# A change to a kernel

A Trainium2 kernel in raw Bass. Each change is traced through the code before it is run; then its result is given, and at the end why.

## The inputs

From the reference program:

~~~python
D_MODEL = 1024
BATCH = 1
SEQ = 256
DEPTH = 4
CHUNK = 64
N_MIXERS = 3
HEAD_DIM = 64
N_HEADS = D_MODEL // HEAD_DIM
D_FF = -(-8 * D_MODEL // (3 * 256)) * 256
RMS_EPS = 1e-6
ROPE_THETA = 10000.0
RW_DECAY_LORA = max(32, int(round(1.8 * D_MODEL ** 0.5 / 32)) * 32)
RW_AAA_LORA = max(32, int(round(1.8 * D_MODEL ** 0.5 / 32)) * 32)
RW_MV_LORA = max(32, int(round(1.3 * D_MODEL ** 0.5 / 32)) * 32)
RW_GATE_LORA = max(32, int(round(0.6 * D_MODEL ** 0.8 / 32)) * 32)
RW_GN_EPS = HEAD_DIM * 1e-5
SB_QBLOCK = 128
DS_TOPK_MAX = 256
DS_IDX_HEADS = 8
DS_IDX_DIM = 64
DS_QBLOCK = CHUNK
DS_IN_WIDTH = 3 * D_MODEL + DS_IDX_HEADS * DS_IDX_DIM + DS_IDX_DIM + DS_IDX_HEADS
N_RWKV = (DEPTH + 2) // 3
N_SB = (DEPTH + 1) // 3
N_DSA = DEPTH // 3
DEPTH_2 = 2
H_NA = 4
H_DIL = 6
H_GQ = 6
H_GKV = 2
NA_W = H_NA * HEAD_DIM
DIL_W = H_DIL * HEAD_DIM
GQ_W = H_GQ * HEAD_DIM
GKV_W = H_GKV * HEAD_DIM
D_MIX = NA_W + DIL_W + GQ_W
GRID_W = 64
NA_KH_MAX = 8
NA_KW = 16
def setup_inputs(seed=0):
    out = dict(first_inputs(seed))
    for name, value in second_inputs(seed + 1).items():
        if name != "x":
            out[name + "_2"] = value
    return out
def setup_inputs(seed=0):
    import zlib
    import numpy as np
    out = dict(_drawn_inputs(seed))
    spreads = {}
    factors = {'norm_ffn': 2.986,
     'rw_w1': 8.0,
     'rw_w2': 8.0,
     'rw_v0': 45.346,
     'rw_v1': 17.867,
     'rw_k_k': 4.075,
     'rw_ln_w': 5.504,
     'ds_q_norm': 8.0,
     'ds_k_norm': 8.0,
     'q_norm_g_2': 4.538,
     'k_norm_g_2': 4.429,
     'out_norm_g_2': 2.856,
     'norm2_g_2': 3.694,
     'conv_b_2': 5.477,
     'rw_v2': 6.867,
     'rpb_2': 3.196}
    for name, (base, spread) in spreads.items():
        noise = np.random.default_rng([zlib.crc32(name.encode()), seed]).standard_normal(out[name].shape)
        drawn = base * np.exp(spread * noise) if base else spread * noise
        out[name] = jnp.asarray(drawn.astype(out[name].dtype))
    for name, factor in factors.items():
        out[name] = (out[name] * factor).astype(out[name].dtype)
    return out
~~~

## The kernel

This version passes the check below. Parts that the changes do not touch are left out, as marked.

~~~python
import numpy as np
import concourse.bass as bass
from concourse import mybir
from contextlib import ExitStack, contextmanager
D, S, P = 1024, 256, 128
KT = D // P
NT = S // P
NH, HD = 16, 64
F_FF = 2816
FT = F_FF // P
CH = 64
N_SEL, IDX_HEADS = 64, 8
# ... lines 13 to 21 left out
UNITS = {"rwkv": 38, "stick": 32, "dsa": 38, "multi": 32, "ffn": 44}
TAB = {}
_at = 0
# ... lines 25 to 32 stand in the diff
VEC = {}
_at = 0
for _n, _w in ([(f"mix_g{i}", KT) for i in range(6)] + [(f"ffn_g{i}", KT) for i in range(6)]
# ... lines 36 to 44 left out
class Steps:
    def __init__(self, eng, sem):
        self.eng, self.sem, self.n, self.off = eng, sem, 0, 0
    def did(self, ins):
        ins.then_inc(self.sem, 1)
        self.n += 1
    def settle(self):
        self.eng.wait_ge(self.sem, self.off + self.n)
    @contextmanager
    def repeat(self, count, per, first=0):
        with self.eng.Fori(first, first + count) as i:
            before, self.off = self.n, i * per - first * per
            yield i
            assert self.n - before == per, (self.n - before, per)
        self.n, self.off = before + count * per, 0
# ... lines 60 to 83 left out
def build_program(nc, layers, x_in, wa, wd, tab_in, vec_in, na_in, out):
# ... lines 85 to 90 left out
    with ctx:
# ... lines 92 to 94 left out
        hT = sb("hT", [P, KT, S])
        sq = sb("sq", [P, KT, S])
        qkv = sb("qkv", [P, 29, S])
        vtok = sb("vtok", [P, NT, D])
        oT = sb("oT", [P, KT, S])
# ... lines 100 to 102 left out
        tab = sb("tab_sb", [P, TAB_W])
        vec = sb("vec_sb", [P, VEC_W])
        planes = sb("planes", [P, 8, KT * S])
# ... lines 106 to 108 left out
        work = sb("work", [P, 8, S])
# ... lines 110 to 112 left out
        def split(name, shape, offset):
            return nc.alloc_sbuf_tensor_at(name, shape, f32r, offset=offset)
# ... lines 115 to 123 left out
        def T(name):
            a, w = TAB[name]
            return tab[:, a:a + w]
# ... lines 127 to 129 left out
                else vec[:, a + k:a + k + 1]
        B = [ctx.enter_context(nc.psum_tensor(f"bank{i}", [P, 512], f32)) for i in range(8)]
        sems = {}
# ... lines 133 to 148 stand in the diff
        s = sems
        N_CONST = 2
        block = ctx.enter_context(nc.Block())
        def zm_(h):
            return planes[:, 0, (h % 4) * 512:(h % 4) * 512 + 384]
        def ln_(h):
            return planes[:, 2, (h % 2) * 512:(h % 2) * 512 + 384]
        def lg_(h):
            return planes[:, 2, 1024 + (h % 2) * 512:1024 + (h % 2) * 512 + 384]
        def plane(j):
            return planes[:, j, :].rearrange("p (k t) -> p k t", k=KT)
        def norm_bank(m):
            return B[2] if m and plan[m - 1]["kind"] != "ffn" else B[6]
        CC = NT
        kk_, em, kb, bb, gate, bonus = plane(0), plane(3), plane(4), plane(5), plane(6), plane(7)
        kq = planes[:, 1:3, :].rearrange("p a (k c q t) -> p (a k) c q t", k=KT // 2, c=CC, q=2)
        sc = [qkv[:, 8 * c:8 * c + 8, :].rearrange("p a b -> p (a b)").rearrange("p (i n) -> p i n", i=4)
# ... lines 166 to 183 stand in the diff
                pe.wait_ge(s["xm_ready"], 48 * r + 8 * (j + 1))
                project(L, 8 * j, 8, x_split[j])
            def loaded(n):
                pe.wait_ge(a_loaded[(u + n) % 4], 16 * ((u + n) // 4 + 1))
                return ring_a[:, (u + n) % 4, :]
            def low(n, dst, m):
                pe.wait_ge(s["w_lo"], L["us"] + n + 1)
                return product(dst[:, 0:S], w_split[:, (u + n) % 4, :, :], x_split[m])
# ... lines 192 to 198 left out
            pe.wait_ge(s["proj_evac"], L["proj"] + 24)
# ... lines 200 to 216 left out
            for n in range(KT):
# ... lines 218 to 220 left out
                mm(B[n % 4][:, 0:S], T("head_ones"), sq[:, n, :], start=True, stop=True).then_inc(s["kk_sum"], 1)
            for n in range(KT):
                pe.wait_ge(s["rk_ready"], 8 * r + n + 1)
                if n >= 4:
                    pe.wait_ge(s["bonus_ready"], 8 * r + n - 3)
                mm(B[4 + n % 4][:, 0:S], T("head_ones"), hT[:, n, :], start=True, stop=True)\
                    .then_inc(s["rk_sum"], 1)
            pe.wait_ge(s["v_final"], 8 * r + 8)
# ... lines 229 to 231 left out
            pe.wait_ge(s["bonus_ready"], 8 * r + 8)
            for g in range(4):
                if g >= 2:
                    pe.wait_ge(s["kt_ready"], 4 * r + g - 1)
                src = kb if g < 2 else bb
                for i in range(4):
                    last = nc.tensor.transpose(B[2 + g % 2][:, i * P:(i + 1) * P], src[:, 4 * (g % 2) + i, 0:P],
                                               T("ident"))
# ... lines 240 to 328 stand in the diff
                    if n >= 2:
                        pe.wait_ge(s["gn_c"], 8 * r + n - 1)
                    mm(B[n % 2][:, 0:S], T("head_mean"), oT[:, n, :], start=True, stop=True)\
                        .then_inc(s["gn_mu"], 1)
                if n >= 2:
                    m = n - 2
                    pe.wait_ge(s["gn_sq"], 8 * r + m + 1)
                    if m >= 2:
                        pe.wait_ge(s["gn_std"], 8 * r + m - 1)
                    mm(B[2 + m % 2][:, 0:S], T("head_mean"), sq[:, m, :], start=True, stop=True)\
                        .then_inc(s["gn_var"], 1)
            out_proj(L, 30, rw_o_split, skipped=3)
        def rwkv_act(act, L, A, evac, xm_hi, out_split):
# ... lines 342 to 353 left out
            A(work[32:64, 6, :], B[2][32:64, 0:S], ACT.Copy).then_inc(s["lora1_ready"], 1)
            for n in range(KT):
# ... lines 356 to 361 left out
                A(gate[:, n, :], B[p][:, 0:S], ACT.Copy).then_inc(s["lora2_ready"], 1)
            for n in range(KT):
                act.wait_ge(s["kk_raw"], 8 * r + n + 1)
                A(sq[:, n, :], kk_[:, n, :], ACT.Square).then_inc(s["kk_sq"], 1)
            for n in range(KT):
# ... lines 367 to 370 left out
                act.wait_ge(s["mid_ready"], r + 1)
# ... lines 372 to 374 left out
                for c in range(CC):
                    cs = slice(c * P, (c + 1) * P)
                    A(dec[:, n, c, 1:P + 1], oT[:, n, cs], ACT.Exp, scale=-KAPPA,
                      bias=small[:, 2 * n + c:2 * n + c + 1])
                    last = A(em[:, n, cs], oT[:, n, cs], ACT.Exp, scale=KAPPA,
                             bias=small[:, 16 + 2 * n + c:17 + 2 * n + c])
                last.then_inc(s["dec_ready"], 1)
            for g in range(4):
# ... lines 383 to 424 stand in the diff
                    A(sq[:, n, :], oT[:, n, :], ACT.Square).then_inc(s["gn_sq"], 1)
                if n >= 1:
                    m = n - 1
                    act.wait_ge(s["gn_var"], 8 * r + m + 1)
                    if m >= 2:
                        act.wait_ge(s["gn_ready"], 8 * r + m - 1)
                    A(work[:, m % 2, :], B[2 + m % 2][:, 0:S], ACT.Sqrt, bias=T("gn_eps")).then_inc(s["gn_std"], 1)
            out_split(L, 30, rw_o_split, lambda n: act.wait_ge(s["gn_ready"], 8 * r + n + 1))
        def p_of(n):
            return n % 2
        def rwkv_dve(dve, L, v, step, lo, tokens_v, out_split, add_out):
# ... lines 436 to 441 left out
            def mixed(group, i, j):
# ... lines 443 to 447 left out
                v.scalar_tensor_tensor(out=work[:, j, :], in0=sq[:, k, :] if num else sq[:, ds(k, 1), :],
                                       scalar=vec[:, a + k:a + k + 1] if num else vec[:, ds(k + a, 1)],
                                       in1=hT[:, k, :] if num else hT[:, ds(k, 1), :],
                                       op0=ALU.mult, op1=ALU.add).then_inc(s["xm_raw"], 1)
# ... lines 452 to 474 left out
            dve.wait_ge(s["proj_evac"], L["proj"] + 24)
            for n in range(KT):
                K, R, Vt, t = qkv[:, 8 + n, :], qkv[:, n, :], qkv[:, 16 + n, :], work[:, n % 2, :]
                dve.wait_ge(s["lora2_ready"], 8 * r + n + 1)
                if j == 0:
                    v.tensor_copy(v_first[:, n, :], Vt).then_inc(s["v_final"], 1)
                else:
# ... lines 482 to 485 left out
                    v.tensor_tensor(Vt, Vt, work[:, 7, :], ALU.add).then_inc(s["v_final"], 1)
                v.tensor_scalar(kk_[:, n, :], K, V(f"k_k_{j}", n), None, ALU.mult).then_inc(s["kk_raw"], 1)
                step.did(v.tensor_scalar(t, bb[:, n, :], 1.0, V(f"k_a_{j}", n), ALU.subtract, ALU.mult))
                dve.wait_ge(s["kk_raw"], 8 * r + n + 1)
                step.settle()
                step.did(v.scalar_tensor_tensor(out=K, in0=t, scalar=1.0, in1=K, op0=ALU.add, op1=ALU.mult))
                step.did(v.tensor_tensor_scan(oT[:, n, :], T("scan_keep"), kb[:, n, :], 0.0, ALU.mult, ALU.add))
# ... lines 493 to 495 left out
                dve.wait_ge(s["v_final"], 8 * r + n + 1)
            mids = oT[:, :, :].rearrange("p k (c t) -> p (k c) t", c=CC)[:, :, P // 2 - 1:P // 2]
            step.did(v.tensor_scalar(small[:, 0:16].unsqueeze(2), mids, KAPPA, None, ALU.mult))
            v.tensor_scalar(small[:, 16:32].unsqueeze(2), mids, -KAPPA, None, ALU.mult).then_inc(s["mid_ready"], 1)
            for n in range(KT):
# ... lines 501 to 515 left out
                step.settle()
                v.tensor_tensor(bb[:, n, :], bb[:, n, :], em[:, n, :], ALU.mult).then_inc(s["keys_ready"], 1)
            v.tensor_tensor(small[:, 40:48].unsqueeze(2), small[:, 32:40].unsqueeze(2), dec[:, :, 0, P:P + 1],
                            ALU.mult).then_inc(s["factor_ready"], 1)
            for n in range(KT):
                dve.wait_ge(s["rk_sum"], 8 * r + n + 1)
                v.tensor_tensor(bonus[:, n, :], B[4 + n % 4][:, 0:S], qkv[:, 16 + n, :], ALU.mult)\
                    .then_inc(s["bonus_ready"], 1)
# ... lines 524 to 547 stand in the diff
                    v.tensor_tensor(oT[:, n, :], oT[:, n, :], B[n % 2][:, 0:S], ALU.subtract)\
                        .then_inc(s["gn_c"], 1)
                if n >= 2:
                    m = n - 2
                    y, sd = oT[:, m, :], work[:, m % 2, :]
                    dve.wait_ge(s["gn_std"], 8 * r + m + 1)
                    step.did(v.reciprocal(sd, sd))
                    step.settle()
                    step.did(v.tensor_tensor(y, y, sd, ALU.mult))
                    step.settle()
                    step.did(v.tensor_scalar(y, y, V(f"ln_w_{j}", m), V(f"ln_b_{j}", m), ALU.mult, ALU.add))
                    step.settle()
                    step.did(v.tensor_tensor(y, y, bonus[:, m, :], ALU.add))
                    step.settle()
# ... lines 562 to 584 stand in the diff
            sp.dma_start(tab[:, :], tab_in).then_inc(s["const_loaded"], 16)
            sp.dma_start(vec[:, :], vec_in).then_inc(s["const_loaded"], 16)
            def load(L, n, i=0):
# ... lines 588 to 590 left out
                elif u >= 4 or not isinstance(i, int):
# ... lines 592 to 619 left out
            sp.dma_start(out, xT[:, :, :]).then_inc(s["stored"], 16)
            sp.wait_ge(s["stored"], 16)
        @block.tensor
        def _(pe):
# ... lines 624 to 637 left out
            def unit(L, n, i, dst, x, skipped=0):
                pe.wait_ge(s["w_lo"], i * 4 + (L["us"] + n - skipped + 1))
                product(dst, w_split[:, (L["u"] + n) % 4, :, :], x).then_inc(s["a_used"], 1)
            def ffn(L):
# ... lines 642 to 645 left out
                def down(i, q, first=False, final=False):
                    pe.wait_ge(s["act_ready"], i * 2 + (FT * f + q + 1))
# ... lines 648 to 667 left out
            def project(L, first, count, x):
                with pe.Fori(0, count // 4) as i:
                    for j in range(4):
                        pe.wait_ge(s["proj_evac"], i * 4 + (L["proj"] + first + j - 3))
                        unit(L, first + j, i, B[4 + (first + j) % 4][:, 0:S], x)
            def project_one(L, n):
                pe.wait_ge(s["proj_evac"], L["proj"] + n - 3)
                unit(L, n, 0, B[4 + n % 4][:, 0:S], h_split)
            def transpose_v(L, dst_done=True):
                for g in range(4):
                    if g >= 2:
                        pe.wait_ge(s["vtok_ready"], L["vt"] + g - 1)
# ... lines 680 to 691 left out
            def stick(L):
# ... lines 693 to 697 left out
                def z(h):
                    po, t = HD * (h % 2), h // 2
# ... lines 700 to 713 left out
                def pv(h):
                    po, t = HD * (h % 2), h // 2
# ... lines 716 to 745 left out
            def softmax_heads(L):
                H, O = L["heads"], L["pairs"]
                def scores(h):
                    po, t = HD * (h % 2), h // 2
                    if h >= 2:
                        pe.wait_ge(s["sm_ready"], H + h - 1)
                    for qt in range(NT):
                        last = mm(B[h % 2][:, qt * S:(qt + 1) * S], qkv[po:po + HD, t, qt * P:(qt + 1) * P],
                                  qkv[po:po + HD, 8 + t, :], start=True, stop=True)
                    last.then_inc(s["s_done"], 1)
# ... lines 756 to 765 left out
                def pv(h):
                    po, t = HD * (h % 2), h // 2
# ... lines 768 to 782 left out
            def dsa(L):
# ... lines 784 to 803 left out
                for i in range(IDX_HEADS):
                    po, t = HD * (i % 2), 24 + i // 2
# ... lines 806 to 851 left out
        def _(act):
            A = nc.scalar.activation
            step = Steps(act, s["act_step"])
# ... lines 855 to 935 left out
            def stick(L):
# ... lines 937 to 958 left out
                def pair(t):
# ... lines 960 to 983 left out
            def softmax_heads(L):
# ... lines 985 to 999 left out
                def pair(t):
# ... lines 1001 to 1009 left out
            def dsa(L):
# ... lines 1011 to 1018 left out
                A(small[:, 16:32], B[5][:, 0:16], ACT.Copy,
                  scale=IDX_HEADS ** -0.5 * HD ** -0.5).then_inc(s["proj_evac"], 1)
# ... lines 1021 to 1041 left out
            def multi(L):
# ... lines 1043 to 1057 left out
                for seg, (a, b) in enumerate(SEGMENTS):
                    act.wait_ge(s["on_sum"], 3 * r + seg + 1)
                    A(work[:, seg, :], B[6 + seg % 2][:, S:2 * S], ACT.Sqrt, bias=T("eps"),
                      scale=1.0 / ((b - a) * P)).then_inc(s["on_std"], 1)
# ... lines 1062 to 1067 left out
        def _(dve):
            v = nc.vector
            step = Steps(dve, s["dve_step"])
# ... lines 1071 to 1188 left out
            def norm_rope(L, n, row, gained, rope):
# ... lines 1190 to 1192 left out
                dst = qkv[:, row, :]
# ... lines 1194 to 1208 left out
                else:
                    step.settle()
                    v.tensor_tensor(dst, x, r, ALU.mult).then_inc(s["qk_ready"], 1)
                dve.wait_ge(s["qk_ready"], g + 1)
            def softmax_heads(L, bias):
                H = L["heads"]
                def shifted(h):
# ... lines 1216 to 1219 left out
                    bb = bias(h)
                    if bb is None:
                        v.tensor_scalar(sm, B[h % 2][:, :], HD ** -0.5, None, ALU.mult).then_inc(s["sm_ready"], 1)
                    else:
                        v.scalar_tensor_tensor(out=sm, in0=B[h % 2][:, :], scalar=HD ** -0.5, in1=bb,
                                               op0=ALU.mult, op1=ALU.add).then_inc(s["sm_ready"], 1)
                    dve.wait_ge(s["sm_ready"], H + h + 1)
                    v.tensor_reduce(small[:, 2 * (h % 2):2 * (h % 2) + 2], sm.rearrange("p (a b) -> p a b", a=NT),
                                    AX.X, ALU.max, negate=True).then_inc(s["nmx_ready"], 1)
# ... lines 1229 to 1242 left out
            def dsa(L):
# ... lines 1244 to 1249 left out
                sc = planes[:, 4, 0:512]
# ... lines 1251 to 1277 left out
            def multi(L):
# ... lines 1279 to 1292 left out
                for seg, (a, b) in enumerate(SEGMENTS):
# ... lines 1294 to 1296 left out
                    for n in range(a, b):
                        v.scalar_tensor_tensor(out=oT[:, n, :], in0=oT[:, n, :], scalar=V(f"out_g{L['idx']}", n),
# ... lines 1299 to 1302 left out
            for L in plan:
                norm(L, f"ffn_g{L['idx']}" if L["kind"] == "ffn" else f"mix_g{MIXER_GAIN[L['kind'], L['idx']]}")
                dict(ffn=ffn, stick=stick, dsa=dsa, multi=multi,
# ... lines 1306 to 1316 stand in the diff
SEGMENTS = [(0, 2), (2, 5), (5, 8)]
MIXER_GAIN = {("rwkv", 0): 0, ("stick", 0): 1, ("dsa", 0): 2, ("rwkv", 1): 3, ("multi", 0): 4, ("multi", 1): 5}
def constants():
    t = np.zeros((P, TAB_W), np.float32)
    def put(name, a):
        o, w = TAB[name]
        t[:, o:o + w] = a
# ... lines 1324 to 1341 left out
    def inv(theta, dim):
        f = np.float32
        return (f(theta) ** (-np.arange(0, dim, 2, dtype=f) / f(dim))).astype(f)
    half = np.arange(32, dtype=np.float32) / np.float32(32)
# ... lines 1346 to 1359 left out
    put("stick_neg", np.where(ok, 0.0, NEG))
    qq = (np.arange(NT)[None, :, None] * P + i[:, None, None])
    vis = q[None, None, :] < (qq // CH + 1) * CH
    put("visible", np.where(vis, 0.0, NEG).reshape(P, -1))
    delta = np.abs(q[None, None, :] - qq)
    count = sum(((delta % dd == 0) & (delta // dd <= (w // 2) // dd)).astype(np.int64)
                for w, dd in ((128, 1), (512, 4), (2048, 16)))
# ... lines 1367 to 1383 stand in the diff
def blocks(w):
    w = np.asarray(w)
    n = w.shape[1] // P
    return w.reshape(KT, P, n, P).transpose(2, 1, 0, 3).reshape(n, P, KT * P)
def padded(w, n):
    return np.concatenate([w, np.zeros((w.shape[0], n - w.shape[1]), w.dtype)], 1)
def layout(layers, I):
    A, Dn = [], []
# ... lines 1392 to 1427 left out
    def put(name, a):
        o, w = VEC[name]
        vec[:, o:o + w] = a
# ... lines 1431 to 1475 left out
~~~

## The check

Each version is built for the chip and then run in the instruction-level simulator with its race detector on. The run must end, and the outputs must be finite and agree with the reference within bounds. A version can fail by a data race, a semaphore race, a deadlock, NaN or inf, wrong values, a read of memory that it has not written, or a refusal by the build. The simulator fills memory that was never written with NaN and refuses most reads of bytes that still belong to an earlier tile.

## Change 1, to the kernel above

~~~diff
--- before.py
+++ after.py
@@ -25,8 +25,9 @@
 for _n, _w in [("ident", P), ("ones", P), ("tri", P), ("head_ones", P), ("head_mean", P),
                ("rot0", P), ("rot1", P), ("rot2", P), ("cos0", S), ("sin0", S), ("cos1", S), ("sin1", S),
                ("cos2", S), ("sin2", S), ("stick_neg", 3 * P), ("visible", 2 * S), ("dilated", 2 * S),
-               ("scan_keep", S), ("rw_mask", 4 * P), ("eps", 1), ("gn_eps", 1), ("pair_neg", P),
-               ("pair_neg_t", P)] + [(f"level{i}", P) for i in range(1, 7)]:
+               ("scan_keep", S), ("rw_mask", 3 * P), ("eps", 1), ("gn_eps", 1), ("same32", P),
+               ("place64", 64), ("eye32", 32)] + [(f"level{i}", P) for i in range(7)] \
+        + [(f"narrow{i}", 32 if i < 5 else 64) for i in range(6)]:
     TAB[_n] = (_at, _w)
     _at += _w
 TAB_W = _at
@@ -133,16 +134,16 @@
         class _S:
             pass
         for n in ("const_loaded x_loaded x_added sq_ready ssum_ready std_ready h_ready a_used d_used silu_ready "
-                  "act_ready conv_ready dve_step act_step pool_step proj_evac vtok_done vtok_ready stored "
+                  "act_ready conv_ready dve_step act_step proj_evac vtok_done vtok_ready stored "
                   "z_done zm_ready ln_ready sp_ready cum_done lg_ready p_ready pv_done ot_evac "
                   "s_done sm_ready nmx_ready e_ready pn_ready t_done pt_ready "
                   "nr_in nr_mm nr_std qk_ready idx_mm idx_relu idx_added wi_mm wi_ready sel_ready na_loaded "
                   "on_sq on_sum on_std on_ready "
                   "xx_ready xm_ready lora1_mm lora1_ready lora2_mm lora2_ready kk_sq kk_sum kk_std kk_done "
                   "cs_ready dec_ready rk_ready rk_sum keys_ready kt_mm kt_ready factor_ready score_mm score_ready "
-                  "inv_init lx_mm q_ready xn_mm xn_ready rhs_mm rhs_ready u_mm u_ready st_mm st_ready y_mm y_ready "
+                  "at_mm lt_ready x_wide xt_ready lx_mm q_ready xn_mm xn_ready rhs_mm rhs_ready u_mm u_ready st_mm st_ready y_mm y_ready "
                   "w_hi w_lo dn_hi dn_lo h_raw h_hi act_raw act_hi xm_raw xm_hi o_raw o_hi o_ready "
-                  "gn_mu gn_c gn_sq gn_var gn_std gn_ready kk_raw v_final bonus_ready mid_ready x_init").split():
+                  "gn_mu gn_c gn_sq gn_var gn_std gn_ready kk_raw v_final bonus_ready mid_ready").split():
             sems[n] = ctx.enter_context(nc.semaphore(n))
         a_loaded = [ctx.enter_context(nc.semaphore(f"a_loaded{i}")) for i in range(4)]
         d_loaded = [ctx.enter_context(nc.semaphore(f"d_loaded{i}")) for i in range(2)]
@@ -166,18 +167,33 @@
               for c in range(CC)]
         inv = [qkv[:, 16:24, :].rearrange("p a b -> p (a b)").rearrange("p (m i n) -> p m i n", m=4, i=4),
                planes[:, 3, :].rearrange("p (m i n) -> p m i n", m=4, i=4)]
-        X, XT, Q, LT = range(4)
+        LT, LT32, LT64, Q = range(4)
+        more = [hT[:, :, :].rearrange("p a b -> p (a b)"), planes[:, 0, :]]
+        wide = [m[:, 0:1024].rearrange("p (m i n) -> p m i n", m=2, i=4) for m in more]
+        XT, X = range(2)
+        qn = [m[:, 1024:1280] for m in more]
+        xn32 = [m[:, 1280:1536].rearrange("p (m i n) -> p m i n", m=2, i=4) for m in more]
+        xn64 = [m[:, 1536:2048].rearrange("p (m i n) -> p m i n", m=2, i=4) for m in more]
         sqf = sq[:, :, :].rearrange("p a b -> p (a b)")
         def lane(t, n):
             return t[:, n, :] if isinstance(n, int) else t[:, ds(n, 1), :]
         def heads_of(g):
             return [(i, 4 * g + i, 2 * g + i // 2, HD * (i % 2)) for i in range(4)]
+        def own(t, w):
+            return t.unsqueeze(2).broadcast_to([P, 4, P // w, w])
+        def block_mask(name, w, width=P):
+            a, _ = TAB[name]
+            return tab[:, a:a + width].rearrange("p (b j) -> p b j", j=w).unsqueeze(1)\
+                .broadcast_to([P, 4, width // w, w])
+        def blocked(t, w):
+            return t.rearrange("p i (b j) -> p i b j", j=w)
+        def width(lv):
+            return 32 if lv < 5 else 64 if lv == 5 else P
+        def step_no(G, lv, c):
+            return (7 * G + lv) * 2 + c + 1
         def four(name):
             a, w = TAB[name]
             return tab[:, a:a + w].unsqueeze(1).broadcast_to([P, 4, P])
-        def two(name):
-            a, w = TAB[name]
-            return tab[:, a:a + w].unsqueeze(1).broadcast_to([P, 2, P])
         def rwkv_pe(pe, L, product, project, transpose_v, out_proj):
             mm, u, r = nc.tensor.matmul, L["u"], L["rw"]
             for j in range(3):
@@ -240,89 +256,135 @@
                 last.then_inc(s["kt_mm"], 1)
             pe.wait_ge(s["vtok_ready"], L["vt"] + 4)
             pe.wait_ge(s["kt_ready"], 4 * r + 4)
-            for g in range(4):
+            def first_step(g):
                 G = 4 * r + g
-                if g:
+                for c in range(CC):
+                    if g:
+                        pe.wait_ge(s["xn_ready"], step_no(G - 1, 6, c))
+                    for i, h, n, po in heads_of(g):
+                        last = mm(B[c + 2 * (i % 2)][:, (i // 2) * P:(i // 2 + 1) * P], bb[po:po + HD, n, c * P:(c + 1) * P],
+                                  kq[po:po + HD, n, c, 0, :], start=True, stop=True)
+                    last.then_inc(s["at_mm"], 1)
+            def level_product(g, lv):
+                G, w = 4 * r + g, width(lv)
+                for c in range(CC):
+                    if lv == 0:
+                        pe.wait_ge(s["lt_ready"], 2 * G + c + 1)
+                    elif lv < 5:
+                        pe.wait_ge(s["xn_ready"], step_no(G, lv - 1, c))
+                    else:
+                        pe.wait_ge(s["x_wide"], 4 * G + 2 * (lv - 5) + c + 1)
+                    for i in range(4):
+                        x = T("eye32") if lv == 0 else xn32[c][:, 0, i, :] if lv < 5 else \
+                            xn64[c][:, 0, i, :] if lv == 5 else wide[c][:, X, i, :]
+                        last = mm(B[c][:, i * w:(i + 1) * w], inv[c][:, (LT32, LT64, LT)[max(0, lv - 4)], i, :], x,
+                                  start=True, stop=True)
+                    last.then_inc(s["lx_mm"], 1)
+            def level_update(g, lv):
+                G, w = 4 * r + g, width(lv)
+                for c in range(CC):
+                    pe.wait_ge(s["q_ready"], step_no(G, lv, c))
+                    if lv:
+                        pe.wait_ge(s["xt_ready"], 6 * 2 * G + 2 * (lv - 1) + c + 1)
+                    if lv == 0:
+                        mm(B[2 + c][:, 0:4 * w], T("ident"), qn[c][:, 0:4 * w], start=True, stop=True)
+                    elif lv < 6:
+                        for i in range(4):
+                            mm(B[2 + c][:, i * w:(i + 1) * w], wide[c][:, XT, i, :], qn[c][:, i * w:(i + 1) * w],
+                               start=True, stop=True)
+                    o = 4 * w if lv < 6 else 0
+                    for i in range(4):
+                        x = T("eye32") if lv == 0 else xn32[c][:, 1, i, :] if lv < 5 else \
+                            xn64[c][:, 1, i, :] if lv == 5 else wide[c][:, XT, i, :]
+                        last = mm(B[2 + c][:, o + i * w:o + (i + 1) * w], inv[c][:, Q, i, :], x,
+                                  start=True, stop=True)
+                    last.then_inc(s["xn_mm"], 1)
+            def scores(g, c, half):
+                G = 4 * r + g
+                for i, h, n, po in heads_of(g)[2 * half:2 * half + 2]:
+                    k = 8 * G + 4 * c + i
+                    if c or half:
+                        pe.wait_ge(s["score_ready"], k - 1)
+                    b, cs = B[6 + i % 2], slice(c * P, (c + 1) * P)
+                    mm(b[:, 0:S], kb[po:po + HD, n, cs], kq[po:po + HD, n, c, :, :].rearrange("p q t -> p (q t)"),
+                       start=True, stop=True)
+                    mm(b[:, S:S + P], bb[po:po + HD, n, cs], kq[po:po + HD, n, c, 1, :],
+                       start=True, stop=True).then_inc(s["score_mm"], 1)
+            def right(g, c):
+                G = 4 * r + g
+                pe.wait_ge(s["score_ready"], 8 * G + 4 * c + 4)
+                if c:
+                    pe.wait_ge(s["st_ready"], G + 1)
+                    pe.wait_ge(s["y_ready"], 2 * G + 1)
+                elif g:
                     pe.wait_ge(s["y_ready"], 2 * G)
-                for c in range(CC):
-                    cs = slice(c * P, (c + 1) * P)
-                    for i, h, n, po in heads_of(g):
-                        if c:
-                            pe.wait_ge(s["score_ready"], 8 * G + i + 1)
-                        q = kq[po:po + HD, n, c, :, :].rearrange("p q t -> p (q t)")
-                        mm(B[i][:, 0:S], kb[po:po + HD, n, cs], q, start=True, stop=True)
-                        mm(B[i][:, S:2 * S], bb[po:po + HD, n, cs], q, start=True, stop=True)
-                        o = (i // 2) * P
-                        mm(B[6 - 2 * c + i % 2][:, o:o + P], kq[po:po + HD, n, c, 0, :], bb[po:po + HD, n, cs],
-                           start=True, stop=True).then_inc(s["score_mm"], 1)
-                for lv in range(1, 7):
-                    for c in range(CC):
-                        if lv == 1:
-                            pe.wait_ge(s["inv_init"], 2 * G + c + 1)
-                            if c == 0:
-                                pe.wait_ge(s["score_ready"], 8 * G + 8)
-                        else:
-                            pe.wait_ge(s["xn_ready"], (6 * G + lv - 2) * 2 + c + 1)
-                        for i in range(4):
-                            last = mm(B[c][:, i * P:(i + 1) * P], inv[c][:, LT, i, :], inv[c][:, X, i, :],
-                                      start=True, stop=True)
-                        last.then_inc(s["lx_mm"], 1)
-                    for c in range(CC):
-                        pe.wait_ge(s["q_ready"], (6 * G + lv - 1) * 2 + c + 1)
-                        if lv < 6:
-                            for i in range(4):
-                                mm(B[2 + c][:, i * P:(i + 1) * P], inv[c][:, XT, i, :], inv[c][:, Q, i, :],
-                                   start=True, stop=True)
-                        for i in range(4):
-                            last = mm(B[4 + c][:, i * P:(i + 1) * P], inv[c][:, Q, i, :], inv[c][:, XT, i, :],
-                                      start=True, stop=True)
-                        last.then_inc(s["xn_mm"], 1)
-                def right(c):
-                    for i, h, n, po in heads_of(g):
-                        b = B[6 + i % 2][:, c * P + (i // 2) * HD:c * P + (i // 2 + 1) * HD]
-                        last = mm(b, sc[c][:, i, 0:P], vtok[:, c, h * HD:(h + 1) * HD], start=True, stop=(c == 0))
-                        if c:
-                            o = (i // 2) * HD
-                            last = mm(b, kq[po:po + HD, n, 1, 0, :], work[po:po + HD, 4, o:o + HD],
-                                      start=False, stop=True)
-                    last.then_inc(s["rhs_mm"], 1)
-                def solve(c):
-                    pe.wait_ge(s["xn_ready"], (6 * G + 5) * 2 + c + 1)
-                    pe.wait_ge(s["rhs_ready"], 2 * G + c + 1)
-                    for i, h, n, po in heads_of(g):
-                        o = (i % 2) * P + (i // 2) * HD
-                        last = mm(B[c][:, i * HD:(i + 1) * HD], inv[c][:, XT, i, :], work[:, c, o:o + HD],
-                                  start=True, stop=True)
-                    last.then_inc(s["u_mm"], 1)
-                def outputs(c):
-                    pe.wait_ge(s["u_ready"], 2 * G + c + 1)
-                    for i, h, n, po in heads_of(g):
-                        o = c * S + (i // 2) * P
-                        b = B[2 + i % 2][po:po + HD, o:o + P]
-                        mm(b, vtok[:, c, h * HD:(h + 1) * HD], sc[c][:, i, P:2 * P], start=True, stop=False)
-                        last = mm(b, work[:, 2 + c, i * HD:(i + 1) * HD], sc[c][:, i, 3 * P:4 * P],
-                                  start=False, stop=(c == 0))
-                        if c:
-                            last = mm(b, work[po:po + HD, 4, (i // 2) * HD:(i // 2 + 1) * HD],
-                                      kq[po:po + HD, n, 1, 1, :], start=False, stop=True)
-                    last.then_inc(s["y_mm"], 1)
-                right(0)
-                solve(0)
+                for i, h, n, po in heads_of(g):
+                    b = B[4 + i % 2][:, c * P + (i // 2) * HD:c * P + (i // 2 + 1) * HD]
+                    last = mm(b, sc[c][:, i, 0:P], vtok[:, c, h * HD:(h + 1) * HD], start=True, stop=(c == 0))
+                    if c:
+                        o = (i // 2) * HD
+                        last = mm(b, kq[po:po + HD, n, 1, 0, :], work[po:po + HD, 4, o:o + HD],
+                                  start=False, stop=True)
+                last.then_inc(s["rhs_mm"], 1)
+            def solve(g, c):
+                G = 4 * r + g
+                pe.wait_ge(s["rhs_ready"], 2 * G + c + 1)
+                if c == 0:
+                    pe.wait_ge(s["score_ready"], 8 * G + 8)
+                for i, h, n, po in heads_of(g):
+                    o = (i % 2) * P + (i // 2) * HD
+                    last = mm(B[6][:, c * S + i * HD:c * S + (i + 1) * HD], sc[c][:, i, 3 * P:4 * P],
+                              work[:, c, o:o + HD], start=True, stop=True)
+                last.then_inc(s["u_mm"], 1)
+            def state(g):
+                G = 4 * r + g
                 pe.wait_ge(s["u_ready"], 2 * G + 1)
                 for i, h, n, po in heads_of(g):
-                    b = B[4][po:po + HD, (i // 2) * HD:(i // 2 + 1) * HD]
+                    b = B[7][po:po + HD, (i // 2) * HD:(i // 2 + 1) * HD]
                     mm(b, sqf[:, n * P + po:n * P + po + HD], vtok[:, 0, h * HD:(h + 1) * HD],
                        start=True, stop=False)
                     last = mm(b, sqf[:, D + n * P + po:D + n * P + po + HD],
                               work[:, 2, i * HD:(i + 1) * HD], start=False, stop=True)
                 last.then_inc(s["st_mm"], 1)
-                outputs(0)
-                pe.wait_ge(s["st_ready"], G + 1)
-                pe.wait_ge(s["rhs_ready"], 2 * G + 1)
-                right(1)
-                solve(1)
-                pe.wait_ge(s["y_ready"], 2 * G + 1)
-                outputs(1)
+            def outputs(g, c):
+                G = 4 * r + g
+                pe.wait_ge(s["u_ready"], 2 * G + c + 1)
+                for i, h, n, po in heads_of(g):
+                    b = B[4 + i % 2][po:po + HD, S + (i // 2) * P:S + (i // 2 + 1) * P]
+                    mm(b, vtok[:, c, h * HD:(h + 1) * HD], sc[c][:, i, P:2 * P], start=True, stop=False)
+                    last = mm(b, work[:, 2 + c, i * HD:(i + 1) * HD], sc[c][:, i, 2 * P:3 * P],
+                              start=False, stop=(c == 0))
+                    if c:
+                        last = mm(b, work[po:po + HD, 4, (i // 2) * HD:(i // 2 + 1) * HD],
+                                  kq[po:po + HD, n, 1, 1, :], start=False, stop=True)
+                last.then_inc(s["y_mm"], 1)
+            for g in range(5):
+                if g < 4:
+                    first_step(g)
+                if g >= 2:
+                    outputs(g - 2, 1)
+                if g:
+                    scores(g - 1, 0, 0)
+                for lv in range(7):
+                    if g < 4:
+                        level_product(g, lv)
+                    if g:
+                        if lv in (0, 1, 2):
+                            scores(g - 1, (lv + 1) // 2, (lv + 1) % 2)
+                        if lv == 2:
+                            right(g - 1, 0)
+                        if lv == 3:
+                            solve(g - 1, 0)
+                        if lv == 4:
+                            state(g - 1)
+                            outputs(g - 1, 0)
+                        if lv == 5:
+                            right(g - 1, 1)
+                        if lv == 6:
+                            solve(g - 1, 1)
+                    if g < 4:
+                        level_update(g, lv)
+            outputs(3, 1)
             pe.wait_ge(s["y_ready"], 8 * r + 8)
             for n in range(KT + 2):
                 if n < KT:
@@ -383,42 +445,58 @@
                 act.wait_ge(s["kt_mm"], 4 * r + g + 1)
                 A(sqf[:, g * 512:(g + 1) * 512], B[2 + g % 2][:, :], ACT.Copy).then_inc(s["kt_ready"], 1)
             act.wait_ge(s["dec_ready"], 8 * r + 8)
-            for g in range(4):
+            def level_copy(g, lv):
                 G = 4 * r + g
-                for lv in range(1, 7):
-                    for c in range(CC):
-                        act.wait_ge(s["xn_mm"], (6 * G + lv - 1) * 2 + c + 1)
-                        if lv < 6:
-                            A(inv[c][:, X, :, :].rearrange("p i n -> p (i n)"), B[2 + c][:, :], ACT.Copy)
-                        A(inv[c][:, XT, :, :].rearrange("p i n -> p (i n)"), B[4 + c][:, :], ACT.Copy)\
-                            .then_inc(s["xn_ready"], 1)
-                def copy_rhs(c):
-                    act.wait_ge(s["rhs_mm"], 2 * G + c + 1)
-                    A(work[:, c, 0:P], B[6][:, c * P:(c + 1) * P], ACT.Copy)
-                    A(work[:, c, P:2 * P], B[7][:, c * P:(c + 1) * P], ACT.Copy).then_inc(s["rhs_ready"], 1)
-                def copy_u(c):
-                    act.wait_ge(s["u_mm"], 2 * G + c + 1)
-                    A(work[:, 2 + c, :], B[c][:, 0:S], ACT.Copy, scale=-1.0).then_inc(s["u_ready"], 1)
-                def copy_y(c):
-                    act.wait_ge(s["y_mm"], 2 * G + c + 1)
-                    for p in range(2):
-                        po = HD * p
-                        last = A(oT[po:po + HD, 2 * g:2 * g + 2, c * P:(c + 1) * P],
-                                 B[2 + p][po:po + HD, c * S:(c + 1) * S].rearrange("p (a b) -> p a b", a=2),
-                                 ACT.Copy)
-                    last.then_inc(s["y_ready"], 1)
-                copy_rhs(0)
-                copy_u(0)
-                act.wait_ge(s["st_mm"], G + 1)
-                act.wait_ge(s["factor_ready"], r + 1)
+                for c in range(CC):
+                    act.wait_ge(s["xn_mm"], step_no(G, lv, c))
+                    if lv < 5:
+                        dst, src = more[c][:, 1280:1536], B[2 + c][:, 0:S]
+                    elif lv == 5:
+                        dst, src = more[c][:, 1536:2048], B[2 + c][:, :]
+                    else:
+                        dst, src = sc[c][:, :, 3 * P:4 * P], B[2 + c][:, :].rearrange("p (i n) -> p i n", i=4)
+                    A(dst, src, ACT.Copy).then_inc(s["xn_ready"], 1)
+            def copy_rhs(g, c):
+                act.wait_ge(s["rhs_mm"], 8 * r + 2 * g + c + 1)
+                A(work[:, c, 0:P], B[4][:, c * P:(c + 1) * P], ACT.Copy)
+                A(work[:, c, P:2 * P], B[5][:, c * P:(c + 1) * P], ACT.Copy).then_inc(s["rhs_ready"], 1)
+            def copy_u(g, c):
+                act.wait_ge(s["u_mm"], 8 * r + 2 * g + c + 1)
+                A(work[:, 2 + c, :], B[6][:, c * S:(c + 1) * S], ACT.Copy, scale=-1.0).then_inc(s["u_ready"], 1)
+            def copy_y(g, c):
+                act.wait_ge(s["y_mm"], 8 * r + 2 * g + c + 1)
+                for p in range(2):
+                    po = HD * p
+                    last = A(oT[po:po + HD, 2 * g:2 * g + 2, c * P:(c + 1) * P],
+                             B[4 + p][po:po + HD, S:2 * S].rearrange("p (a b) -> p a b", a=2), ACT.Copy)
+                last.then_inc(s["y_ready"], 1)
+            def copy_state(g):
+                act.wait_ge(s["st_mm"], 4 * r + g + 1)
+                if g == 0:
+                    act.wait_ge(s["factor_ready"], r + 1)
                 for t in range(2):
-                    last = A(work[:, 4, t * HD:(t + 1) * HD], B[4][:, t * HD:(t + 1) * HD], ACT.Copy,
+                    last = A(work[:, 4, t * HD:(t + 1) * HD], B[7][:, t * HD:(t + 1) * HD], ACT.Copy,
                              scale=small[:, 40 + 2 * g + t:41 + 2 * g + t])
                 last.then_inc(s["st_ready"], 1)
-                copy_y(0)
-                copy_rhs(1)
-                copy_u(1)
-                copy_y(1)
+            for g in range(5):
+                if g >= 2:
+                    copy_y(g - 2, 1)
+                for lv in range(7):
+                    if g:
+                        if lv == 2:
+                            copy_rhs(g - 1, 0)
+                        if lv == 3:
+                            copy_u(g - 1, 0)
+                        if lv == 4:
+                            copy_state(g - 1)
+                            copy_y(g - 1, 0)
+                        if lv == 5:
+                            copy_rhs(g - 1, 1)
+                        if lv == 6:
+                            copy_u(g - 1, 1)
+                    if g < 4:
+                        level_copy(g, lv)
+            copy_y(3, 1)
             for n in range(KT + 1):
                 if n < KT:
                     act.wait_ge(s["gn_c"], 8 * r + n + 1)
@@ -524,24 +602,65 @@
             tokens_v(L)
             dve.wait_ge(s["keys_ready"], 8 * r + 8)
             dve.wait_ge(s["bonus_ready"], 8 * r + 8)
-            for g in range(4):
+            def first_masks(g):
+                for c in range(CC):
+                    G = 4 * r + g
+                    dve.wait_ge(s["at_mm"], 2 * G + c + 1)
+                    a = TAB["rw_mask"][0]
+                    lt = inv[c][:, LT, :, :]
+                    for p in range(2):
+                        step.did(v.tensor_tensor(lt[:, p::2, :], B[c + 2 * p][:, 0:S].rearrange("p (i n) -> p i n", i=2),
+                                                 tab[:, a:a + P].unsqueeze(1).broadcast_to([P, 2, P]), ALU.mult))
+                    step.settle()
+                    step.did(v.tensor_tensor(lt, lt, four("ident"), ALU.add))
+                    step.settle()
+                    v.tensor_tensor(inv[c][:, LT32, :, :], lt, four("same32"), ALU.mult).then_inc(s["lt_ready"], 1)
+            def factor(g, lv):
+                G, w = 4 * r + g, width(lv)
+                for c in range(CC):
+                    dve.wait_ge(s["lx_mm"], step_no(G, lv, c))
+                    src = B[c][:, 0:4 * w].rearrange("p (i n) -> p i n", i=4)
+                    if lv < 6:
+                        a = TAB[f"narrow{lv}"][0]
+                        step.did(v.tensor_tensor(qn[c][:, 0:4 * w].rearrange("p (i n) -> p i n", i=4), src,
+                                                 tab[:, a:a + w].unsqueeze(1).broadcast_to([P, 4, w]), ALU.mult))
+                        step.settle()
+                    v.tensor_tensor(blocked(inv[c][:, Q, :, :], w), own(src, w), block_mask(f"level{lv}", w),
+                                    ALU.mult).then_inc(s["q_ready"], 1)
+            def widen(g, lv):
                 G = 4 * r + g
+                for c in range(CC):
+                    if lv == 4:
+                        dve.wait_ge(s["xn_ready"], step_no(G, lv, c))
+                        for m in range(2):
+                            last = v.tensor_tensor(blocked(xn64[c][:, m, :, :], 32),
+                                                   xn32[c][:, m, :, :].unsqueeze(2).broadcast_to([P, 4, 2, 32]),
+                                                   block_mask("place64", 32, 64), ALU.mult)
+                        last.then_inc(s["x_wide"], 1)
+                    if lv == 5:
+                        dve.wait_ge(s["xn_ready"], step_no(G, lv, c))
+                        v.tensor_tensor(blocked(wide[c][:, X, :, :], 64), own(xn64[c][:, 0, :, :], 64),
+                                        block_mask("head_ones", 64), ALU.mult).then_inc(s["x_wide"], 1)
+            def score_masks(g, c, half):
+                G = 4 * r + g
+                for i in (2 * half, 2 * half + 1):
+                    dve.wait_ge(s["score_mm"], 8 * G + 4 * c + i + 1)
+                    if g and not half:
+                        dve.wait_ge(s["y_mm"], 2 * G - 1 + c)
+                    v.tensor_tensor(sc[c][:, i, 0:3 * P], B[6 + i % 2][:, 0:3 * P], T("rw_mask"), ALU.mult)\
+                        .then_inc(s["score_ready"], 1)
+            for g in range(5):
+                if g < 4:
+                    first_masks(g)
                 if g:
-                    dve.wait_ge(s["y_mm"], 2 * G)
-                for c in range(CC):
-                    for i in range(4):
-                        dve.wait_ge(s["score_mm"], 8 * G + 4 * c + i + 1)
-                        v.tensor_tensor(sc[c][:, i, :], B[i][:, :], T("rw_mask"), ALU.mult)\
-                            .then_inc(s["score_ready"], 1)
-                    for p in range(2):
-                        v.tensor_tensor(inv[c][:, X, p::2, :],
-                                        B[6 - 2 * c + p][:, 0:S].rearrange("p (a b) -> p a b", a=2),
-                                        two("pair_neg"), ALU.mult).then_inc(s["x_init"], 1)
-                for lv in range(1, 7):
-                    for c in range(CC):
-                        dve.wait_ge(s["lx_mm"], (6 * G + lv - 1) * 2 + c + 1)
-                        v.tensor_tensor(inv[c][:, Q, :, :], B[c][:, :].rearrange("p (i n) -> p i n", i=4),
-                                        four(f"level{lv}"), ALU.mult).then_inc(s["q_ready"], 1)
+                    score_masks(g - 1, 0, 0)
+                for lv in range(7):
+                    if g < 4:
+                        factor(g, lv)
+                    if g and lv < 3:
+                        score_masks(g - 1, (lv + 1) // 2, (lv + 1) % 2)
+                    if g < 4:
+                        widen(g, lv)
             for n in range(KT + 2):
                 if n < KT:
                     dve.wait_ge(s["gn_mu"], 8 * r + n + 1)
@@ -562,23 +681,21 @@
                     v.tensor_tensor(y, y, gate[:, m, :], ALU.mult).then_inc(s["gn_ready"], 1)
             out_split(L, 30, rw_o_split, skipped=3)
             add_out(L, 30, skipped=3)
-        def rwkv_pool(pool, L, pstep):
+        def rwkv_pool(pool, L):
             r = L["rw"]
             g_ = nc.gpsimd
             for g in range(4):
                 G = 4 * r + g
-                for c in range(CC):
-                    m = inv[c]
-                    pool.wait_ge(s["score_ready"], 8 * G + 4 * c + 4)
-                    a2t = sc[c][:, :, 2 * P:3 * P]
-                    pstep.did(g_.tensor_tensor(m[:, XT, :, :], a2t, four("pair_neg_t"), ALU.mult))
-                    pstep.did(g_.tensor_tensor(m[:, LT, :, :], a2t, four("ident"), ALU.add))
-                    pstep.settle()
-                    pstep.did(g_.tensor_tensor(m[:, XT, :, :], m[:, XT, :, :], four("ident"), ALU.add))
-                    pool.wait_ge(s["x_init"], 4 * G + 2 * c + 2)
-                    pstep.settle()
-                    g_.tensor_tensor(m[:, X, :, :], m[:, X, :, :], four("ident"), ALU.add)\
-                        .then_inc(s["inv_init"], 1)
+                for lv in range(6):
+                    for c in range(CC):
+                        pool.wait_ge(s["xn_ready"], step_no(G, lv, c))
+                        w = width(lv)
+                        src = (xn32 if lv < 5 else xn64)[c][:, 1, :, :]
+                        g_.tensor_tensor(blocked(wide[c][:, XT, :, :], w), own(src, w),
+                                         block_mask("same32" if lv < 5 else "head_ones", w), ALU.mult)\
+                            .then_inc(s["xt_ready"], 1)
+                        if lv == 2:
+                            g_.tensor_tensor(inv[c][:, LT64, :, :], inv[c][:, LT, :, :], four("head_ones"), ALU.mult)
         @block.sync
         def _(sp):
             sp.dma_start(xT[:, :, :], x_in).then_inc(s["x_loaded"], 16)
@@ -1306,11 +1423,10 @@
                      rwkv=lambda L: rwkv_dve(dve, L, v, step, lo, tokens_v, out_split, add_out))[L["kind"]](L)
         @block.gpsimd
         def _(pool):
-            pstep = Steps(pool, s["pool_step"])
             pool.wait_ge(s["const_loaded"], 16 * N_CONST)
             for L in plan:
                 if L["kind"] == "rwkv":
-                    rwkv_pool(pool, L, pstep)
+                    rwkv_pool(pool, L)
                 if L["kind"] == "multi":
                     pool.wait_ge(s["h_ready"], 8 * (L["hs"] + 1))
                     pool.dma_start(planes[:, 5, :], na_in[L["idx"], :, :]).then_inc(s["na_loaded"], 16)
@@ -1367,17 +1483,21 @@
     put("dilated", np.where(count > 0, np.log(np.maximum(count, 1)), NEG).reshape(P, -1))
     put("scan_keep", np.where(q % P == 0, 0.0, 1.0)[None, :])
     strict, incl = i[:, None] < i[None, :], i[:, None] <= i[None, :]
-    put("rw_mask", np.concatenate([strict, incl, strict, incl], 1))
+    put("rw_mask", np.concatenate([strict, incl, incl], 1))
     put("eps", EPS)
     put("gn_eps", GN_EPS)
-    pair = (i[:, None] // 2 == i[None, :] // 2) & (i[:, None] > i[None, :])
-    put("pair_neg", -1.0 * pair)
-    put("pair_neg_t", -1.0 * pair.T)
-    for lv in range(1, 7):
+    put("same32", i[:, None] // 32 == i[None, :] // 32)
+    put("place64", np.arange(64)[None, :] // 32 == (i[:, None] // 32) % 2)
+    put("eye32", i[:, None] % 32 == np.arange(32)[None, :])
+    for lv in range(7):
         n = 1 << lv
         blk = ((i[:, None] // (2 * n) == i[None, :] // (2 * n)) & ((i[:, None] // n) % 2 == 1)
                & ((i[None, :] // n) % 2 == 0))
-        put(f"level{lv}", np.eye(P) - blk)
+        full = np.eye(P) - blk
+        put(f"level{lv}", full)
+        if lv < 6:
+            w = 32 if lv < 5 else 64
+            put(f"narrow{lv}", np.take_along_axis(full, i[:, None] // w * w + np.arange(w)[None, :], 1))
     return t
 def cols(vv):
     return np.asarray(vv).reshape(-1, P).T
~~~

### Trace

1. The hunks in order.
   - TAB: `rw_mask` shrinks to 3P. The pair masks go. `same32`, `place64`, `eye32`, `level0` and `narrow0..5` come.
   - Semaphores: `pool_step`, `inv_init` and `x_init` go. `at_mm`, `lt_ready`, `x_wide` and `xt_ready` come.
   - Views: inv slots become LT, LT32, LT64, Q. `wide`, `qn`, `xn32` and `xn64` lie in hT (c=0) and planes 0 (c=1).
   - PE: `first_step`, seven levels, and group g-1's scores, right, solve, state and outputs woven in. Banks 0-3 serve the inverse, 4/5 rhs and y, 6/7 scores, 6 also u, 7 also state.
   - ACT: `level_copy` and the copies of group g-1.
   - DVE: `first_masks`, `factor`, `widen`, `score_masks`.
   - Pool: widens XT and builds LT64.
   - Constants: the matching arrays.

2. Table and views. The columns change by -128-256+128+64+32+128+224 = +192, or 768 B per partition. In `more`, 0:1024 is `wide` (2·4·128), 1024:1280 `qn` (4·64), 1280:1536 `xn32` (2·4·32) and 1536:2048 `xn64` (2·4·64). These are disjoint and fill 2048 = KT·S exactly. The new masks lie inside `tab`, whose loading is awaited through `const_loaded`; Pool prints that wait itself.

3. Is the compact algebra the same inverse? `first_step` gives at[s,t], masked s<t, plus identity, so `LT` used as lhsT multiplies by L. Level 0 has LT32ᵀ·eye32, the compact L. `narrow0` yields Q compact, and the identity matmul copies it as X. Qᵀ·eye32 gives XT. For levels 1 to 4, wide XTᵀ·qn is X·Q in 32 columns. Level 4 has n=16, whose pairs stay inside 32. `place64` sets a 32-block at (p//32)%2. Level 5 uses LT64 and 64 columns. Level 6 uses LT, wide X and wide XT. Index 0 of `xn32`/`xn64` is X and index 1 is XT, while `wide` has XT=0 and X=1; each reader uses its own order. The output offset `o = 4*w` gives 128 for levels 0-4 (ACT reads 0:256), 256 at level 5 (ACT reads 512) and 0 at level 6. Values agree.

4. Counts. `step_no` is (7G+lv)·2+c+1: lx, q, xn_mm and xn_ready each rise 14 per group. Group 0 level 0 gives 1 and 2; G=1 level 3 gives 21 and 22; G=7 level 6 ends at 112. `xt_ready` rises 12 per group, and level lv awaits 12G+2(lv-1)+c+1, the previous level's widening. `x_wide` rises 4: level 5 awaits 4G+c+1, level 6 awaits 4G+2+c+1. Producers match in the order lv, then c.

5. LT64 has no increment: `g_.tensor_tensor(inv[c][:, LT64, :, :], ...)`. Can level 5 read it early? Pool issues it at lv 2, before both lv 3 widenings. PE passes `level_update(g, 4)` only after `xt_ready` reaches 12G+7 and 12G+8, both later Pool instructions. The Trainium skill's GPSIMD page says a core starts N+1 only after its share of N, and an instruction completes when all eight cores are done. So the lv 3 increment implies LT64 has landed. Its input LT is rewritten by DVE only after `at_mm` of G+1, behind `xn_ready` of level 6. Closed.

6. Are compact buffers overwritten under a reader? ACT's copy at lv awaits `xn_mm(lv)`. PE reached that after `xt_ready(lv-1)`, so Pool has read the old `xn32`. Pool rewrites wide XT after `xn_ready(lv)`, which follows PE's read. At level 4 DVE reads `xn32` and writes `xn64`, and PE awaits `x_wide` before ACT's level 5 copy can follow. DVE rewrites Q and qn after `lx_mm(lv)`, which stands behind update lv-1 in PE order; the TensorE page states that matmuls complete in program order. No open pair.

7. Banks 0-3. `first_step(g)` for c writes B[c] and B[c+2], awaiting level 6 of the previous group for that c. The product at lv 0 awaits `lt_ready`, after DVE read both. Later products await `xn_ready` or `x_wide`, each behind DVE's read of B[c] and ACT's of B[2+c]. With K=64, row half i%2 selects different banks, so row tiles do not share one. In group 0, `kt_ready` clears banks 2 and 3.

8. Banks 4-7. `right(0)` writes columns 0:128 of 4/5, `right(1)` 128:256 and outputs 256:512. `right(1)` awaits y(0) and state copied; `outputs(g-1, 1)` follows `rhs_ready` in `solve`; `right(0)` of the next group awaits `y_ready` 2G. `solve(0)` awaits `score_ready` 8G+8 before B[6]; `solve(1)` follows the u(0) copy through `outputs(0)`. Next scores follow `outputs(g-2, 1)`, which awaited u(1). B[7] state is copied before `right(1)` proceeds. Score k awaits k-1, exactly the mask of score k-2 on that bank. Each accumulation pair is issued back to back, so no second start clears an open group.

9. XT in sc columns 3P:4P is written by ACT at level 6. `solve(g-1, 1)` precedes `level_update(g, 6)`, so the old XT has been read. At g=4 `first_step` is skipped; does `solve(3, 0)` await the last XT? It awaits `rhs_ready`, raised by `copy_rhs(3, 0)`, which ACT issues after `level_copy(3, 6)`; ACT is strict FIFO. Closed. `score_masks` rewrites 0:3P after `y_mm` 2G-1+c, exactly `outputs(G-1, c)`. Consumers moved consistently: strict at 0:P, v mask at P:2P, u mask at 2P:3P.

10. Deadlock across queues, iteration g=1. PE: first_step, scores(0,0,0), product 0, scores(0,0,1), update 0. DVE: first_masks, score_masks(0,0,0), factor 0, score_masks(0,0,1). Each wait points to earlier work. At lv 2 PE issues right before update 2, and ACT copies rhs before level 2. At lv 3 `solve(0)` needs the masks that DVE issues after factor 2, ahead of factor 3. At lv 4 state, copy_state, outputs(0) and copy_y agree. At lv 5 and 6 rhs(1) and u(1) agree. At g=4 the group 3 work remains, after `outputs(2, 1)` and its copy, and the PE, ACT and DVE queues run it.

11. Does reusing hT or planes 0 harm a live value? hT's printed last reader is the `rk_sum` matmul, and kk_'s printed readers come before the keys. DVE awaits `keys_ready` and `bonus_ready`, and PE's first step follows `bonus_ready` 8r+8 and `kt_ready`. Whether a `split` tensor overlays them is in lines left out. Legality: Pool takes only SBUF operands, DVE has one PSUM input, and patterns have three free dimensions.

12. Forecast: no fault stands. The riskiest access is LT64, written without its own increment; the `xt_ready` wait of `level_update(g, 4)` covers it. The remaining doubt is hidden aliasing and builder rules, so a pass is expected.

Verdict before the run: it passes the check (chance of passing: 84 in 100).

### Result

The version passed the check.

## Why change 1 passed

A near version failed with a data race:

~~~text
PsumBankConflict: PSUM bank conflict (core 0): Activation READ(bank2) and the earlier DVE READ(bank2) both use PSUM bank 2, partitions 0-31, and nothing orders them: the earlier instruction is DVE instruction #300 and engine Activation is only synchronized with DVE instructions through #297.
Prior Instruction I-15269 : DVE TensorTensor wait:S[xn_mm]>=11 out=[dt.float32@hT_set+512:[[2048, 128], [1, 512]]] in=[dt.float32@bank2_set:[[512, 128], [64, 4], [0, 2], [1, 64]], dt.float32@tab_sb_set+384:[[5954, 128], [0, 4], [1, 128]]] op=AluOpType.mult  update:S[x_wide]++1
[cut]
~~~

From that version to this one:

~~~diff
--- before.py
+++ after.py
@@ -316,4 +316,7 @@
                 if c:
                     pe.wait_ge(s["st_ready"], G + 1)
+                    pe.wait_ge(s["y_ready"], 2 * G + 1)
+                elif g:
+                    pe.wait_ge(s["y_ready"], 2 * G)
                 for i, h, n, po in heads_of(g):
                     b = B[4 + i % 2][:, c * P + (i // 2) * HD:c * P + (i // 2 + 1) * HD]
@@ -327,4 +330,6 @@
                 G = 4 * r + g
                 pe.wait_ge(s["rhs_ready"], 2 * G + c + 1)
+                if c == 0:
+                    pe.wait_ge(s["score_ready"], 8 * G + 8)
                 for i, h, n, po in heads_of(g):
                     o = (i % 2) * P + (i // 2) * HD
@@ -345,6 +350,4 @@
                 G = 4 * r + g
                 pe.wait_ge(s["u_ready"], 2 * G + c + 1)
-                if c:
-                    pe.wait_ge(s["y_ready"], 2 * G + 1)
                 for i, h, n, po in heads_of(g):
                     b = B[4 + i % 2][po:po + HD, S + (i // 2) * P:S + (i // 2 + 1) * P]
@@ -450,5 +453,5 @@
                         dst, src = more[c][:, 1280:1536], B[2 + c][:, 0:S]
                     elif lv == 5:
-                        dst, src = more[c][:, 1792:2048], B[2 + c][:, S:2 * S]
+                        dst, src = more[c][:, 1536:2048], B[2 + c][:, :]
                     else:
                         dst, src = sc[c][:, :, 3 * P:4 * P], B[2 + c][:, :].rearrange("p (i n) -> p i n", i=4)
@@ -636,7 +639,6 @@
                         last.then_inc(s["x_wide"], 1)
                     if lv == 5:
-                        dve.wait_ge(s["xn_mm"], step_no(G, lv, c))
-                        v.tensor_tensor(blocked(wide[c][:, X, :, :], 64),
-                                        own(B[2 + c][:, 0:S].rearrange("p (i n) -> p i n", i=4), 64),
+                        dve.wait_ge(s["xn_ready"], step_no(G, lv, c))
+                        v.tensor_tensor(blocked(wide[c][:, X, :, :], 64), own(xn64[c][:, 0, :, :], 64),
                                         block_mask("head_ones", 64), ALU.mult).then_inc(s["x_wide"], 1)
             def score_masks(g, c, half):
~~~

The place most easily broken is bank 2 (and 3) at level 5, where X and XT together fill the bank and two engines want them. Here only ACT reads it: `dst, src = more[c][:, 1536:2048], B[2 + c][:, :]`. DVE then takes X from SBUF, `own(xn64[c][:, 0, :, :], 64)`, behind `dve.wait_ge(s["xn_ready"], step_no(G, lv, c))`, which ACT raises after its copy.

The near version had DVE wait on `xn_mm`, the same semaphore that releases ACT's copy, and read `B[2 + c][:, 0:S]` while ACT read `B[2 + c][:, S:2 * S]`. The message's DVE instruction I-15269 waits for xn_mm>=11, which is `step_no(0, 5, 0)`, and writes hT+512, wide X of c=0. The message names the engine Activation, but its instruction is cut; among the level copies only the level 5 copy fits, since DVE had already waited for `xn_ready` of level 4 and the level 6 copy stands behind `x_wide`.

The deciding rule comes from the message and the Trainium skill's PSUM page: two engines may not use one bank in one quadrant at once, reads against reads included, even at disjoint columns. The new dependence is also live: PE's level 6 product waits for `x_wide`, and the next group's `first_step` for `xn_ready` of level 6, so nothing overwrites the bank early.

The trace in hindsight. The forecast was right. 

Step 7 carried bank 2, the one that the near version's message names. It places the later products behind "DVE's read of B[c] and ACT's of B[2+c]", which is true because DVE's level 5 source is `xn64`, but it never asked whether DVE and ACT could read one bank together. It covers banks 2 and 3 at group 0 but is silent on the earlier readers of banks 0 and 1, some in left-out lines. Step 12 named LT64 as the riskiest access; the near run shows the bank 2 read was a real hazard.

Step 11 rested on left-out lines for the reuse of hT and planes 0. The pass settles the builder doubt, and the aliasing doubt for the simulator only; no chip run is shown.

To carry over. When a rewrite packs two results into one PSUM bank, list each engine that reads that bank after the same matmul semaphore; two readers on different engines that share a quadrant of it need an order between them, even for disjoint columns.
